# Two-layer transformer: feed-forward blocks, convolution and attention mixers, memory cross-attention

A Trainium2 kernel in Tile, and a series of changes to it. Each change is traced through the code, then its result is given.

The kernel keeps the residual stream in `x` and multiplies it by weights that `Stream` loads into `raw` chunks and splits into high and low parts in `whi` and `wlo`, eight weight tiles to a block. `Order` decides the order in which the code emits work: matmul fillers advance a modelled clock by their cost, and delayed tasks such as `sums`, `spread` and the evacuations are emitted once the clock has passed their time. TensorE accumulates into `acc` and `sc` PSUM tiles, `join` adds the two halves into a `w1` tile, and ScalarE and VectorE apply the norm scale, the gate and the next split. While `pe.kept` is set, `keep` and `ws.pin` hold the chosen instructions to program order; other ready work may be reordered as tile slots and data allow.

## The inputs

The reference program's inputs, by name, type and shape:

~~~text
x: float32 [1, 256, 1024]
mem: float32 [1, 256, 1024]
ffn1_norm: float32 [2, 1024]
ffn1_w_gate: float32 [2, 1024, 2816]
ffn1_w_up: float32 [2, 1024, 2816]
ffn1_w_down: float32 [2, 2816, 1024]
mix_norm: float32 [2, 1024]
ev_w_in: float32 [1, 1024, 2304]
ev_conv_w: float32 [1, 3, 512]
ev_sinks: float32 [1, 8]
ev_w_out: float32 [1, 1024, 1024]
od_w_in: float32 [1, 1024, 2048]
od_w_out: float32 [1, 1024, 1024]
rel_bias: float32 [32, 8]
xa_norm: float32 [2, 1024]
xa_w_q: float32 [2, 1024, 512]
xa_w_kv: float32 [2, 1024, 1024]
xa_w_o: float32 [2, 512, 1024]
mem_norm: float32 [1024]
ffn2_norm: float32 [2, 1024]
ffn2_w_gate: float32 [2, 1024, 2816]
ffn2_w_up: float32 [2, 1024, 2816]
ffn2_w_down: float32 [2, 2816, 1024]
final_norm: float32 [1024]
~~~

## The kernel

This version passes the check below. Parts that the changes do not touch are left out, as marked.

~~~python
import heapq
import math
from collections import deque
from contextlib import ExitStack
from itertools import chain
import numpy as np
import concourse.bacc as bacc
import concourse.bass as bass
import concourse.tile as tile
from concourse import mybir
from concourse.bass_utils import run_bass_kernel_spmd
from concourse.masks import make_identity
F32 = mybir.dt.float32
F32R = mybir.dt.float32r
AF = mybir.ActivationFunctionType
ALU = mybir.AluOpType
AX = mybir.AxisListType
PSUM = bass.MemoryType.PSUM
DRAM = bass.MemoryType.DRAM
P = 128
D = 1024
KT = D // P
S = 256
FF = 2816
FT = FF // P
DEPTH = 2
EPS = 1e-6
NEG = -1e30
BUCKETS = 32
MAX_DIST = 128
WINDOW = 128
WARM = 8
BLK = 8
CHUNK = 16
SIDE = 4
FIRST = KT * SIDE
STEP = S + SIDE * P
NTILES = 4 * (2 * KT * FT + FT * KT) + KT * 18 + KT * KT + KT * 16 + KT * KT + 2 * (KT * 12 + 4 * KT)
NORMS = ["ffn1_norm", "mix_norm", "xa_norm", "ffn2_norm"]
VCOL = {(n, l): (i * DEPTH + l) * KT for i, n in enumerate(NORMS) for l in range(DEPTH)}
VCOL["mem_norm"] = len(NORMS) * DEPTH * KT
VCOL["conv"] = VCOL["mem_norm"] + KT
VCOL["sinks"] = VCOL["conv"] + 3 * 4
NVEC = VCOL["sinks"] + 8
class Stream:
    AHEAD_BLOCKS = 4
    AHEAD_CHUNKS = 3
    BUFS = 5
    def __init__(self, nc, pool, first, src):
        self.nc, self.pool, self.first, self.src = nc, pool, first, src
        self.order = []
        self.raw, self.split = {}, {}
        self.n_loaded = FIRST // BLK
        self.n_split = 0
        self.due = deque()
        self.n_due = 0
        self.fine = False
        self.part = None
        self.ahead = 2
        self.pin = None
    def _raw(self):
        return self.pool.tile([P, CHUNK * P], F32, name="raw", bufs=4)
    def load_first(self, x, xT):
        rows = []
        for k in range(KT):
            if k % 2 == 0:
                t = self.raw[k // 2] = self._raw()
            o = k % 2 * STEP
            if k % 2 == 0 and k > 0:
                self.nc.sync.dma_start(x[:, k:k + 2], xT[:, k:k + 2])
            cuts = (0, S + P, STEP) if k == 0 else (0, STEP) if k == 1 else (S, STEP)
            for i, j in zip(cuts, cuts[1:]):
                (self.nc.scalar if k == 1 else self.nc.sync).dma_start(t[:, o + i:o + j], self.first[k][:, i:j])
            rows.append(t[:, o:o + S] if k < 2 else x[:, k])
        self.nc.sync.dma_start(x[:, :2], xT[:, :2])
        return rows
    def chunk_of(self, b):
        if b * BLK < FIRST:
            return b, (S, STEP + S)
        c, o = divmod(b * BLK - FIRST, CHUNK)
        return FIRST // BLK + c, (o * P, (o + BLK // 2) * P)
    def _load_to(self, n):
        while self.n_loaded < min(n, FIRST // BLK + (NTILES - FIRST) // CHUNK):
            c = self.n_loaded
            t = self.raw[c] = self._raw()
            self.nc.sync.dma_start(t, self.src[c - FIRST // BLK])
            self.n_loaded += 1
    def _due_to(self, n):
        while self.n_due < min(n, NTILES // BLK):
            self.due.append(self.n_due)
            self.n_due += 1
    def begin(self):
        b = self.due.popleft()
        c, (left, right) = self.chunk_of(b)
        self._load_to(c + 1)
        hi = self.pool.tile([P, BLK * P], F32R, name="whi", bufs=self.BUFS)
        lo = self.pool.tile([P, BLK * P], F32R, name="wlo", bufs=self.BUFS)
        self.split[b] = (hi, lo)
        self.split.pop(b - self.BUFS, None)
        self.n_split = b + 1
        return hi, lo, self.raw[c], left, right
    def piece(self, block, i, j):
        hi, lo, raw, left, right = block
        o = left + i * P if i < BLK // 2 else right + (i - BLK // 2) * P
        src, at = raw[:, o:o + (j - i) * P], slice(i * P, j * P)
        for ins in (self.nc.scalar.activation(hi[:, at], src, AF.Copy),
                    self.nc.vector.tensor_tensor(lo[:, at], src, hi[:, at].bitcast(F32), op=ALU.subtract)):
            if self.pin:
                self.pin(ins)
    def step(self):
        if self.part:
            self.piece(self.part, BLK // 2, BLK)
            self.part = None
        elif self.due:
            self.part = self.begin()
            self.piece(self.part, 0, BLK // 2)
    def fill(self):
        if self.part:
            self.step()
        if not self.due:
            return
        block = self.begin()
        cuts = (0, BLK // 2, BLK) if self.fine else (0, BLK)
        for i, j in zip(cuts, cuts[1:]):
            self.piece(block, i, j)
    def flush(self):
        while self.due or self.part:
            self.fill()
    def take(self, name, layer, row, col, n=1, rows=1):
        i = len(self.order)
        for k in range(n):
            at = k % 2 * P
            self.order.append((name, layer, row, col + k * P, 1) if n == 1 else
                              (name, layer, row, col + 2 * at + k // 2, 2) if rows == 1 else
                              (name, layer, row + at, col + k // 2, 2))
        b, o = divmod(i, BLK)
        assert o + n <= BLK and n in (1, 4)
        self._load_to(self.chunk_of(b)[0] + 1 + self.AHEAD_CHUNKS)
        self._due_to(b + 1 + self.ahead)
        while self.n_split <= b:
            self.fill()
        if self.part and self.n_split == b + 1 and o + n > BLK // 2:
            self.step()
        hi, lo = self.split[b]
        return hi[:, o * P:(o + n) * P], lo[:, o * P:(o + n) * P]
class Order:
    def __init__(self):
        self.t = 0.0
        self.tasks = []
        self.n = 0
        self.kept = False
    def after(self, delay, fn, cost):
        heapq.heappush(self.tasks, (self.t + delay, self.n, fn, cost))
        self.n += 1
    def run(self, fillers):
        fillers = deque(fillers)
        while self.tasks or fillers:
            if self.tasks and self.tasks[0][0] <= self.t:
                self._task()
                continue
            ready = fillers[0][0]() if fillers else math.inf
            if ready <= self.t or (fillers and not self.tasks):
                _, fn, cost = fillers.popleft()
                self.t = max(self.t, ready if ready < math.inf else self.t)
                self.t += cost
                fn()
            elif self.tasks and self.tasks[0][0] <= ready:
                self.t = self.tasks[0][0]
                self._task()
            else:
                self.t = ready
    def _task(self):
        _, _, fn, cost = heapq.heappop(self.tasks)
        self.t += cost
        fn()
def always():
    return 0.0
def paired(t):
    return t.rearrange("p (b a) -> p a b", b=2)
def halves(t):
    return t.rearrange("p (b a) -> p b a", b=2)
def unpaired(ps):
    return ps.rearrange("p (a b) -> p b a", b=2)
class Split:
    def __init__(self, t):
        v = t.rearrange("p (b m a) -> p b m a", b=2, m=2)
        self.v, self.hi, self.lo = v, v[:, :, 0], v[:, :, 1]
        self.both = paired(t)
        self.high, self.low = self.both[:, :P], self.both[:, P:]
def build(nc, tc, ctx, a):
    consts = ctx.enter_context(tc.tile_pool(name="consts", bufs=1))
    wpool = ctx.enter_context(tc.tile_pool(name="wpool", bufs=1))
    act = ctx.enter_context(tc.tile_pool(name="act", bufs=1))
    psum = ctx.enter_context(tc.tile_pool(name="psum", bufs=1, space=PSUM))
    dram = ctx.enter_context(tc.tile_pool(name="dram", bufs=1, space=DRAM))
    def acc_tile():
        return psum.tile([P, 512], F32, name="acc", bufs=4)
    def sc_tile():
        return psum.tile([P, 512], F32, name="sc", bufs=2)
    def tr_tile():
        return psum.tile([P, 512], F32, name="tr", bufs=2)
    def w1():
        return act.tile([P, S], F32, name="w1", bufs=8)
    def w2():
        return act.tile([P, 512], F32, name="w2", bufs=6)
    def p2():
        return act.tile([P, 512], F32R, name="p2", bufs=4)
    x = consts.tile([P, KT, S], F32, name="x")
    vecs = consts.tile([P, NVEC], F32, name="vecs")
    warm = consts.tile([P, P], F32, name="warm")
# ... lines 211 to 215 left out
    ident = consts.tile([P, P], F32, name="ident")
    make_identity(nc, ident)
    ones = consts.tile([P, 1], F32, name="ones")
    nc.gpsimd.memset(ones, 1.0)
    mhalf = consts.tile([P, 2], F32, name="mhalf")
    nc.gpsimd.memset(mhalf, -0.5)
    nc.scalar.activation(act.tile([P, 2], F32, name="ms", bufs=2), warm[:, :2], AF.Silu)
# ... lines 223 to 226 left out
    def col(key, k):
        c = VCOL[key] + k
        return vecs[:, c:c + 1]
    class Normed:
        pass
    def new_normed(key, name, n_bufs, keep=False):
        n = Normed()
        n.key = key
        n.x = [None] * KT
        n.name, n.n_bufs = name, n_bufs
        n.acc = None
        n.ready = False
        n.waiting = []
        n.keep = keep
        return n
    def normed_tile(n, k, src, stream=None):
        g = col(n.key, k)
        n.x[k] = x2 = Split(act.tile([P, 2 * S], F32R, name=n.name, bufs=n.n_bufs))
        nc.scalar.activation(x2.hi, halves(src), AF.Copy, scale=g)
        nc.vector.scalar_tensor_tensor(x2.lo, halves(src), g, x2.hi.bitcast(F32), op0=ALU.mult, op1=ALU.subtract)
        if stream is not None:
            squares(n, k, stream)
    def keep(ins):
        return tc.keep_in_program_order(ins) if pe.kept else ins
    def squares(n, k, stream, pairs=KT - 2):
        if k < pairs:
            if k % 2 == 0:
                return
            sq = w2()
            keep(nc.scalar.activation(sq, stream[:, k - 1:k + 1].rearrange("p k s -> p (k s)"), AF.Square))
            if k == 1:
                n.acc = sq
            else:
                keep(nc.vector.tensor_tensor(n.acc, n.acc, sq, op=ALU.add))
            if k == pairs - 1:
                two, n.acc = n.acc, act.tile([P, S], F32, name="sqacc", bufs=2)
                keep(nc.vector.tensor_tensor(n.acc, two[:, :S], two[:, S:], op=ALU.add))
        else:
            sq = act.tile([P, S], F32, name="sq", bufs=1)
            nc.scalar.activation(sq, stream[:, k], AF.Square)
            nc.vector.tensor_tensor(n.acc, n.acc, sq, op=ALU.add)
    def norm_scale(n, delay=2300, unpin=False, wide=True, turn=True):
        def sums():
            pt = tr_tile()
            ms = act.tile([P, 2], F32, name="ms", bufs=2)
            for t in range(2):
                part = n.acc[:, t * P:(t + 1) * P]
                if turn:
                    nc.tensor.transpose(pt[:, t * P:(t + 1) * P], part, ident)
                else:
                    keep(nc.tensor.matmul(pt[:, t:t + 1], part, ones, start=True, stop=True))
            if turn:
                nc.vector.tensor_reduce(ms, halves(pt[:, :S]), axis=AX.X, op=ALU.add)
            keep(nc.vector.tensor_scalar(ms, ms if turn else pt[:, :2], 1.0 / D, EPS, op0=ALU.mult, op1=ALU.add))
            n.rcol = act.tile([P, 2], F32, name="rcolm" if n.keep else "rcol", bufs=1 if n.keep else 2)
            nc.gpsimd.tensor_tensor(n.rcol, ms, mhalf, op=ALU.pow)
            pe.after(*((2900 if pe.kept else 2200, spread, 120) if wide else (1400, known, 0)))
        def spread():
            pt = tr_tile()
            for t in range(2):
                keep(nc.tensor.transpose(pt[:, t * P:(t + 1) * P], n.rcol[:, t:t + 1].to_broadcast([P, P]), ident))
            n.rbc = act.tile([P, S], F32, name="rbcm" if n.keep else "rbc", bufs=1 if n.keep else 2)
            keep(nc.scalar.activation(n.rbc, pt[:, :S], AF.Copy))
            known()
        def known():
            n.ready = True
            ws.fine = False
            if unpin and not pe.kept:
                ws.pin = None
            n.pending = len(n.waiting)
            for i, fn in enumerate(n.waiting):
                pe.after(i * 2000, fn, 0) if pe.kept else fn()
            n.waiting = []
        pe.after(delay, sums, 250)
    def when_scaled(n, fn):
        if n.ready:
            fn()
        else:
            n.waiting.append(fn)
    def mm(ps, w, x2, start, stop):
        keep(nc.tensor.matmul(ps, w[0], x2.both, start=start, stop=False))
        keep(nc.tensor.matmul(ps[:, :S], w[1], x2.high, start=False, stop=stop))
    def mm_narrow(ps, w, x2, start, stop):
        nc.tensor.matmul(ps[:, :S], w[0], x2.high, start=start, stop=False)
        nc.tensor.matmul(ps[:, :S], w[0], x2.low, start=False, stop=False)
        nc.tensor.matmul(ps[:, :S], w[1], x2.high, start=False, stop=stop)
    def join(out, ps):
        keep(nc.scalar.activation(halves(out), unpaired(ps[:, S:]), AF.Copy))
        keep(nc.vector.tensor_tensor(halves(out), unpaired(ps[:, :S]), halves(out), op=ALU.add))
        return out
    def group(name, layer, c, n, evac, scaled=True):
        cell = []
        def part(ks):
            def go():
                if ks[0] == 0:
                    cell.append(acc_tile())
                ps = cell[0]
                for k in ks:
                    mm_narrow(ps, ws.take(name, layer, k * P, c), n.x[k], k == 0, k == KT - 1)
                if ks[-1] == KT - 1:
                    src = unpaired(ps[:, :S])
                    if not scaled:
                        evac(src)
                        return
                    if not n.ready:
                        src = halves(w1())
                        nc.scalar.activation(src, unpaired(ps[:, :S]), AF.Copy)
                    when_scaled(n, lambda: evac(src))
            return always, go, len(ks) * 327
        return [part(range(4)), part(range(4, 8))]
    def group_tok(name, layer, c, n, evac):
        ps = []
        def part(ks):
            def go():
                if ks[0] == 0:
                    ps.extend(acc_tile() for _ in range(2))
                for k in ks:
                    wh, wl = (paired(w) for w in ws.take(name, layer, k * P, c, 4))
                    for t in range(2):
                        xh, xl = (n.x[k].v[:, t, h] for h in range(2))
                        nc.tensor.matmul(ps[t], xh, wh, start=k == 0, stop=False)
                        nc.tensor.matmul(ps[t], xh, wl, start=False, stop=False)
                        nc.tensor.matmul(ps[t], xl, wh, start=False, stop=k == KT - 1)
                if ks[-1] == KT - 1:
                    when_scaled(n, lambda: evac(ps))
            return always, go, len(ks) * 1300
        return [part(range(k, k + 2)) for k in range(0, KT, 2)]
    def add_to_x(j, part, nxt):
        nc.vector.tensor_tensor(halves(x[:, j]), part, halves(x[:, j]), op=ALU.add)
        normed_tile(nxt, j, x[:, j], x)
    def split_into(x2, src):
        nc.scalar.activation(x2.hi, src, AF.Copy)
        nc.vector.tensor_tensor(x2.lo, src, x2.hi.bitcast(F32), op=ALU.subtract)
        return x2
    def h_tile():
        return Split(act.tile([P, 2 * S], F32R, name="h", bufs=FT))
    def split_tile(src):
        return split_into(h_tile(), src)
    def split_all(parts):
        for hi, _, src in parts:
            nc.scalar.activation(hi, src, AF.Copy)
        for hi, lo, src in parts:
            nc.vector.tensor_tensor(lo, src, hi.bitcast(F32), op=ALU.subtract)
    def to_tokens(out):
        tok = dram.tile([S, D], F32, name="tok")
        to = tok.rearrange("(c i) (k p j) -> p k i c j", i=32, p=4, j=32)
        for k in range(0, KT, 2):
            t = act.tile([P, 2 * S], F32, name="q2", bufs=2)
            tc.keep_in_program_order(nc.vector.transpose(t, x[:, k:k + 2].rearrange("p k s -> p (k s)")))
            for p in range(4):
                for i in range(2):
                    tc.keep_in_program_order(nc.gpsimd.dma_start(
                        to[p, k + i], t[32 * p:32 * p + 32, i * S:(i + 1) * S].rearrange("i (c j) -> i c j", j=32)))
        nc.gpsimd.dma_start(out, tok.rearrange("(u q) f -> q u f", u=2))
    def ffn(which, layer, n, nxt, first=False, last=False):
        h = [None] * FT
        cur = {}
        def gates():
            for f in range(SIDE):
                cur[f, 0] = (acc_tile if f < SIDE // 2 else sc_tile)()
            for k in range(KT):
                for f in range(SIDE):
                    w = ws.take(f"{which}_w_gate", layer, k * P, f * P)
                    mm(cur[f, 0], w, n.x[k], k == 0, k == KT - 1)
            pe.kept, ws.pin = True, tc.keep_in_program_order
            ws.fill()
            for k in range(4):
                squares(n, k, x, KT)
            ws.fill()
            for f in range(SIDE):
                cur[f, 0] = join(w1(), cur[f, 0])
            ws._due_to(FIRST // BLK + 3)
            ws.fill()
            for k in range(4, KT):
                squares(n, k, x, KT)
        def gate_up(f, part, ks):
            def go():
                if ks[0] == 0:
                    cur[f, part] = acc_tile()
                ps = cur[f, part]
                w = f"{which}_w_{'up' if part else 'gate'}"
                for k in ks:
                    mm(ps, ws.take(w, layer, k * P, f * P), n.x[k], k == 0, k == KT - 1)
                if ks[-1] == KT - 1:
                    if pe.kept:
                        ws.flush()
                    cur[f, part] = join(w1(), ps)
                    if part == 1:
                        if n.ready and pe.kept:
                            n.pending += 1
                        when_scaled(n, lambda: evac(f, cur[f, 0], cur[f, 1]))
                    if not n.ready:
                        ws.flush()
            return always, go, len(ks) * 327
        def evac(f, g, u):
            if pe.kept:
                evac_steps(f, g, u)
                return
            nc.vector.tensor_tensor(g, g, n.rbc, op=ALU.mult)
            nc.scalar.activation(g, g, AF.Silu)
            ws.fill()
            nc.vector.tensor_tensor(u, g, u, op=ALU.mult)
            ws.fill()
            h[f] = split_tile(halves(u))
            ws.flush()
        def evac_steps(f, g, u):
            def gate():
                keep(nc.vector.tensor_tensor(g, g, n.rbc, op=ALU.mult))
                keep(nc.scalar.activation(g, g, AF.Silu))
                pe.after(1300, high, 0)
            def high():
                keep(nc.vector.tensor_tensor(u, g, u, op=ALU.mult))
                h[f] = h_tile()
                keep(nc.scalar.activation(h[f].hi, halves(u), AF.Copy))
                pe.after(1300, low, 0)
            def low():
                keep(nc.vector.tensor_tensor(h[f].lo, halves(u), h[f].hi.bitcast(F32), op=ALU.subtract))
                n.pending -= 1
                if not n.pending:
                    pe.kept, ws.pin, ws.ahead = False, None, ws.AHEAD_BLOCKS
            gate()
        def down(j):
            def go():
                ps = acc_tile()
                ws.fine = j == KT - 1
                for k in range(FT):
                    w = ws.take(f"{which}_w_down", layer, k * P, j * P)
                    (mm_narrow if ws.fine else mm)(ps, w, h[k], k == 0, k == FT - 1)
                t = w1()
                part = unpaired(ps[:, :S]) if ws.fine else halves(join(t, ps))
                nc.vector.scalar_tensor_tensor(halves(t), part, 0.5, halves(n.rbc), op0=ALU.mult, op1=ALU.mult)
                add_to_x(j, halves(t), nxt)
                ws.flush()
            return always, go, FT * 327
        def down_tok():
            late = 2 * (ws.BUFS - 1)
            half_r = act.tile([P, 2], F32, name="half_r", bufs=1)
            pe.after(30000, lambda: nc.vector.tensor_scalar(half_r, n.rcol, 0.5, None, op0=ALU.mult), 0)
            pss, got, mean = {}, {}, [EPS, EPS]
            def part(fs, *regions):
                c = regions[0][1] // 512
                def go():
                    for f in fs:
                        if (f, c) not in got:
                            got[f, c] = ws.take(f"{which}_w_down", layer, f * P, c * 512, 4)
                        for reg in regions:
                            u, c0, c1 = reg
                            if f == 0:
                                pss[reg] = (sc_tile if c == 1 and c1 - c0 == 512 else acc_tile)()[:, :c1 - c0]
                            ps = pss[reg]
                            wh, wl = (paired(w)[:, (c0 - c * 512) // 2:(c1 - c * 512) // 2] for w in got[f, c])
                            hh, hl = (h[f].v[:, u, m] for m in range(2))
                            nc.tensor.matmul(ps, hh, wh, start=f == 0, stop=False)
                            nc.tensor.matmul(ps, hh, wl, start=False, stop=False)
                            nc.tensor.matmul(ps, hl, wh, start=False, stop=f == FT - 1)
                    if fs[-1] == FT - 1:
                        for u, c0, c1 in regions:
                            evac_tok(u, slice(c0, c1), pss[u, c0, c1])
                return always, go, sum(len(fs) * (c1 - c0) * 654 // 512 for _, c0, c1 in regions)
            def evac_tok(u, at, ps):
                y = xtok[:, u, at]
                nc.vector.scalar_tensor_tensor(y, ps, half_r[:, u:u + 1], y, op0=ALU.mult, op1=ALU.add)
                ms = act.tile([P, 1], F32, name="mean", bufs=4)
                junk = w2()[:, :at.stop - at.start]
                nc.vector.tensor_tensor_reduce(junk, y, y, 1.0 / D, mean[u], ALU.mult, ALU.add, ms)
                mean[u] = ms
                if at.stop < D:
                    nc.gpsimd.tensor_tensor(y, y, gfin[:, at], op=ALU.mult)
                    return
                r = act.tile([P, 1], F32, name="rcol", bufs=2)
                nc.gpsimd.tensor_tensor(r, ms, mhalf[:, 0:1], op=ALU.pow)
                nc.vector.tensor_tensor(y, y, gfin[:, at], op=ALU.mult)
                out = a["out"][u * P:(u + 1) * P]
                cuts = (0, 384, 704, D)
                nc.scalar.activation(xtok[:, u, :cuts[1]], xtok[:, u, :cuts[1]], AF.Copy, scale=r)
                nc.scalar.dma_start(out[:, :cuts[1]], xtok[:, u, :cuts[1]])
                for i, j in zip(cuts[1:], cuts[2:]):
                    nc.vector.tensor_scalar(xtok[:, u, i:j], xtok[:, u, i:j], r, None, op0=ALU.mult)
                    nc.sync.dma_start(out[:, i:j], xtok[:, u, i:j])
            end = range(FT - late, FT)
            right = ((0, 512, D), (1, 512, 768), (1, 768, D))
            return [part(range(i, i + 2), (0, 0, 512), (1, 0, 512)) for i in range(0, FT, 2)] + [
                part(range(FT - late), *right)] + [part(end, reg) for reg in right]
        norm_scale(n, 16500 if first else 2300, unpin=True, turn=not first)
        parts = (range(4), range(4, KT))
        ups = [(always, gates, FIRST * 327)] if first else []
        ups += [gate_up(f, part, ks) for f in range(FT) for part in range(2) for ks in parts
                if not (first and part == 0 and f < SIDE)]
        if last:
            xtok = act.tile([P, 2, D], F32, name="bias", bufs=1)
            gfin = act.tile([P, D], F32, name="kT", bufs=1)
            src = a["final_norm"]
            nc.sync.dma_start(gfin, bass.AP(tensor=src.tensor, offset=src.offset, ap=[[0, P], [1, D]]))
            when_scaled(n, lambda: pe.after(6000, lambda: to_tokens(xtok), 0))
        pe.run(ups + (down_tok() if last else [down(j) for j in range(KT)]))
    def small(name):
        return act.tile([P, 2], F32, name=name, bufs=4)
    def normalize(pr, spans, den):
        inv = small("inv")
        nc.vector.reciprocal(inv, den)
        for t, (a0, a1) in enumerate(spans):
            nc.scalar.activation(pr[:, a0:a1], pr[:, a0:a1], AF.Copy, scale=inv[:, t:t + 1])
    CAUSAL = ((0, P), (P, 3 * P))
    FULL = ((0, S), (S, 2 * S))
    def softmax(pss, bias, sink):
        pr = w2()
        neg, den = small("neg"), small("den")
        for t, (a0, a1) in enumerate(CAUSAL):
            view = halves if len(pss[t].shape) == 3 else lambda v: v
            b = bias[:, :] if t else bias[:, P:]
            nc.vector.tensor_tensor_reduce(view(pr[:, a0:a1]), pss[t], view(b), -1.0,
                                           -NEG if sink is None else sink[1], ALU.add, ALU.min, neg[:, t:t + 1])
        for t, (a0, a1) in enumerate(CAUSAL):
            nc.scalar.activation(pr[:, a0:a1], pr[:, a0:a1], AF.Exp, bias=neg[:, t:t + 1], scale=-1.0,
# ... lines 541 to 550 left out
    def q2_tile():
        return Split(act.tile([P, 2 * S], F32R, name="q2", bufs=2))
# ... lines 553 to 650 left out
    def attend_causal(q, k2, bias, prs):
        def go_scores():
            q2 = split_into(q2_tile(), halves(q))
            ps = sc_tile()
            for t, (out, kh, kl) in enumerate(((ps[:, :P], k2.hi[:, 0], k2.lo[:, 0]), (ps[:, P:3 * P], k2.high, k2.low))):
                qh, ql = (q2.v[:, t, m] for m in range(2))
                nc.tensor.matmul(out, qh, kh, start=True, stop=False)
                nc.tensor.matmul(out, qh, kl, start=False, stop=False)
                nc.tensor.matmul(out, ql, kh, start=False, stop=True)
            prs.append(softmax([ps[:, :P], unpaired(ps[:, P:3 * P])], bias, None))
        pe.after(1400, go_scores, 680)
    def attend_two(q, k2, v2, biases, sinks, done):
        state = {}
        def go_scores():
            q2 = split_into(q2_tile(), halves(q))
            both = [sc_tile(), sc_tile()]
            for t in range(2):
                ps = both[t][:, :(t + 1) * S]
                kh, kl = (paired(k)[:, :(t + 1) * P] for k in k2)
                qh, ql = (q2.v[:, t, m] for m in range(2))
                nc.tensor.matmul(ps, qh, kh, start=True, stop=False)
                nc.tensor.matmul(ps, qh, kl, start=False, stop=False)
                nc.tensor.matmul(ps, ql, kh, start=False, stop=True)
            state["p"] = [softmax([ps[:, :(t + 1) * S].rearrange("p (k s) -> p s k", s=2)[:, s] for t, ps in enumerate(both)],
                                  biases[s], sinks[s]) for s in range(2)]
            weigh_two(state["p"], v2, store, 5600)
        def store(out):
            x2 = h_tile()
            parts = [(slice(64 * s, 64 * s + 64), out[64 * s:64 * s + 64, s]) for s in range(2)]
            split_all([(x2.hi[r], x2.lo[r], halves(src)) for r, src in parts])
            done(x2)
        pe.after(1400, go_scores, 1000)
    def out_proj(name, layer, o, nxt, early):
        n_k = len(o)
        fillers = []
        for js, cuts in ((range(0, 4), (0, *early, n_k)), (range(4, 8), (0, n_k))):
            ps = {}
            for part, j in [(range(*cut), j) for cut in zip(cuts, cuts[1:]) for j in js]:
                def ready(part=part):
                    got = [o[k] for k in part]
                    return math.inf if any(g is None for g in got) else max(g[1] for g in got)
                def go(j=j, part=part, ps=ps):
                    if part[0] == 0:
                        ps[j] = acc_tile()
                    for k in part:
                        mm_narrow(ps[j], ws.take(name, layer, k * P, j * P), o[k][0], k == 0, k == n_k - 1)
                    if part[-1] == n_k - 1:
                        add_to_x(j, unpaired(ps[j][:, :S]), nxt)
                        ws.flush()
                fillers.append((ready, go, len(part) * 327))
        return fillers
    line = dram.tile([2, 8, 384], F32, name="line")
    dists = dram.tile([2, P, 8, 384], F32, name="dists")
    def make_bias(behind):
        t = act.tile([8, 768 + BUCKETS + 1], F32, name="kT", bufs=1)
        by, tab = t[:, :768], t[:, 768:]
        nc.gpsimd.tensor_copy(tab[:, :1], behind[:8, :1])
        nc.gpsimd.dma_start(tab, a["table"])
        w, near = 384, S - BUCKETS // 2
        for col, i, j in runs():
            if i < near:
                nc.gpsimd.tensor_copy(by[:, w + i:w + j], tab[:, col:col + 1].to_broadcast([8, j - i]))
        nc.gpsimd.tensor_copy(by[:, w + near:w + S], tab[:, BUCKETS // 2:BUCKETS])
        for i, j in ((0, S - WINDOW), (w + S, w + 384)):
            nc.gpsimd.tensor_copy(by[:, i:j], tab[:, BUCKETS:].to_broadcast([8, j - i]))
# ... lines 716 to 720 left out
    def load_bias(which):
        t = act.tile([P, 8, 256], F32, name="bias", bufs=1)
        nc.gpsimd.dma_start(t, bass.AP(tensor=dists.tensor, offset=dists.offset + which * P * 8 * 384 + 127,
                                       ap=[[8 * 384 - 1, P], [384, 8], [1, 256]]))
        return t
    made = {}
    def k_groups(name, layer, c, n, k2):
        def evac(h):
            def fn(t):
                k = w1()
                nc.vector.tensor_tensor(halves(k), t, halves(n.rbc), op=ALU.mult)
                split_into(k2[h], halves(k))
            return fn
        return [f for h in range(4) for f in group(name, layer, c + h * P, n, evac(h))]
    def v_group(name, layer, c, n, vh, vl):
        def evac(pss):
            for t, ps in enumerate(pss):
                r = n.rcol[:, t:t + 1]
                nc.scalar.activation(vh[:, t], ps, AF.Copy, scale=r)
                nc.vector.scalar_tensor_tensor(vl[:, t], ps, r, vh[:, t].bitcast(F32), op0=ALU.mult, op1=ALU.subtract)
        return group_tok(name, layer, c, n, evac)
# ... lines 742 to 744 left out
        def evac(t):
            r = mn.rcol[:, t:t + 1]
            nc.scalar.activation(vh[:, t, at], ps[t], AF.Copy, scale=r)
            nc.vector.scalar_tensor_tensor(vl[:, t, at], ps[t], r, vh[:, t, at].bitcast(F32), op0=ALU.mult, op1=ALU.subtract)
        def part(k0):
            def go():
                if k0 == 0:
                    ps.extend(acc_tile()[:, :S] for _ in range(2))
                w = [[paired(w) for w in ws.take("xa_w_kv", layer, k * P, 512 + half * S, 4, 2)] for k in (k0, k0 + 2)]
                for t in range(2):
                    for k in range(k0, k0 + 4):
                        xh, xl = (mn.x[k].v[:, t, m] for m in range(2))
                        wh, wl = (w[:, k % 2 * P:(k % 2 + 1) * P] for w in w[(k - k0) // 2])
                        nc.tensor.matmul(ps[t], xh, wh, start=k == 0, stop=False)
                        nc.tensor.matmul(ps[t], xh, wl, start=False, stop=False)
                        nc.tensor.matmul(ps[t], xl, wh, start=False, stop=k == KT - 1)
                    if k0 + 4 == KT:
                        evac(t)
                if k0 + 4 == KT:
                    made[layer, half] = pe.t + 1300
            return always, go, 8 * 3 * 112
        return [part(0), part(4)]
    def collector(o, i):
        def done(t):
            o[i] = (t, pe.t + 900)
        return done
    def kv2_tiles():
        k = act.tile([P, 4 * S], F32R, name="kT", bufs=1)
        for s in range(4):
            r = slice(64 * (1 - s % 2), 64 * (1 - s % 2) + 64)
            nc.gpsimd.memset(k[r, s * S:(s + 1) * S].bitcast(F32), 0.0)
        v = act.tile([P, 2 * S], F32R, name="v", bufs=1)
        return (k[:, :2 * S], k[:, 2 * S:]), (v[:, :S], v[:, S:])
    def even_mixer(n, nxt, bias, sinks, kv2, extra):
        k2, v2 = kv2
        o = [None] * 8
        def evac_k(t):
            kT = w1()
            nc.vector.tensor_tensor(halves(kT), t, halves(n.rbc), op=ALU.mult)
            for s in range(2):
                r, at = slice(64 * s, 64 * s + 64), slice(s * S, (s + 1) * S)
                nc.scalar.activation(k2[0][r, at], kT[r], AF.Copy)
                nc.vector.tensor_tensor(k2[1][r, at], kT[r], k2[0][r, at].bitcast(F32), op=ALU.subtract)
# ... lines 788 to 790 left out
            def go():
                pt = tr_tile()
                for i in range(2):
                    nc.tensor.transpose(pt[:, i * P:(i + 1) * P], vT[:, i * P:(i + 1) * P], ident)
                nc.scalar.activation(v2[0], pt[:, :S], AF.Copy)
                nc.vector.tensor_tensor(v2[1], pt[:, :S], v2[0].bitcast(F32), op=ALU.subtract)
            pe.after(800, go, 150)
        def evac_q(i):
            def fn(t):
                q = w1()
                nc.vector.scalar_tensor_tensor(halves(q), t, 64 ** -0.5, halves(n.rbc), op0=ALU.mult, op1=ALU.mult)
                attend_two(q, k2, lambda t: [v[:, t * P:(t + 1) * P] for v in v2], [bias[:, i], bias[:, i + 4]],
                           [[t[:, h:h + 1] for t in sinks] for h in (i, i + 4)], collector(o, 4 + i))
            return fn
        conv = {}
        def evac_c(c):
            def fn(t):
                conv[c] = act.tile([P, S], F32, name="cg", bufs=1)
                nc.scalar.activation(halves(conv[c]), t, AF.Copy)
            return fn
        def square_scale():
            n.rsq = act.tile([P, S], F32, name="sq", bufs=1)
            nc.scalar.activation(n.rsq, n.rbc, AF.Square)
        def evac_u(c):
            def fn(t):
                u = w1()
                nc.vector.tensor_tensor(halves(u), t, halves(n.rsq), op=ALU.mult)
                cv = act.tile([P, S + 2], F32, name="cv", bufs=2)
                nc.gpsimd.memset(cv[:, :2], 0.0)
                nc.gpsimd.tensor_tensor(cv[:, 2:], u, conv[c], op=ALU.mult)
                conv[c] = cv
            return fn
        def evac_b(c):
            def fn(t):
                cv = conv[c]
                taps = [col("conv", j * 4 + c) for j in range(3)]
                b = w1()
                nc.vector.tensor_tensor(halves(b), t, halves(n.rbc), op=ALU.mult)
                y = w1()
                nc.scalar.activation(y, cv[:, :S], AF.Copy, scale=taps[0])
                nc.vector.scalar_tensor_tensor(y, cv[:, 1:S + 1], taps[1], y, op0=ALU.mult, op1=ALU.add)
                nc.vector.scalar_tensor_tensor(y, cv[:, 2:S + 2], taps[2], y, op0=ALU.mult, op1=ALU.add)
                nc.vector.tensor_tensor(y, y, b, op=ALU.mult)
                collector(o, c)(split_tile(halves(y)))
                ws.flush()
            return fn
        W = "ev_w_in"
# ... lines 838 to 846 left out
    def odd_mixer(n, nxt, bias, extra):
        k2 = [h_tile() for _ in range(4)]
        vh, vl = (act.tile([P, 2, 512], F32R, name=name, bufs=1) for name in ("kT", "v"))
        o = [None] * 8
        prs = [[] for _ in range(4)]
        def evac_q(h):
            c, s = divmod(h, 2)
            def store(out):
                tiles = [h_tile() for _ in range(2)]
                split_all([(t.hi, t.lo, halves(out[:, i])) for i, t in enumerate(tiles)])
                for i, t in enumerate(tiles):
                    collector(o, 2 * c + i)(t)
            def fn(t):
                q = w1()
                nc.vector.scalar_tensor_tensor(halves(q), t, 128 ** -0.5, halves(n.rbc), op0=ALU.mult, op1=ALU.mult)
                attend_causal(q, k2[c], bias[:, h], prs[c])
                if s == 1:
                    weigh_two(prs[c], lambda t: [v[:, t, c * P:(c + 1) * P] for v in (vh, vl)], store, 6600)
            return fn
        W = "od_w_in"
# ... lines 867 to 871 left out
    def memory(layer, n, nxt, k2):
        o = [None] * 4
        v2 = act.tile([P, 2, 2, 512], F32R, name="bias", bufs=1)
        def scale():
            n.rs = small("rs")
            nc.vector.tensor_scalar(n.rs, n.rcol, 128 ** -0.5, None, op0=ALU.mult)
        def evac_q(h):
            def fn(t):
                at = slice(h * P, (h + 1) * P)
                attend_all(n, split_into(q2_tile(), t), k2[h], lambda u: (v2[:, 0, u, at], v2[:, 1, u, at]),
                           lambda: made.get((layer, h // 2), math.inf), collector(o, h))
                ws.step()
            return fn
        when_scaled(n, scale)
        norm_scale(n, wide=False)
        ws.pin = tc.keep_in_program_order
        f = [group("xa_w_q", layer, h * P, n, evac_q(h), scaled=False) for h in range(4)]
        v = [mem_v_group(layer, i, v2[:, 0], v2[:, 1]) for i in range(2)]
        pe.run(f[0] + f[1] + v[0] + f[2] + f[3] + v[1] + out_proj("xa_w_o", layer, o, nxt, (2, 3)))
    xn = lambda key: new_normed(key, "x", KT)
    n = xn(("ffn1_norm", 0))
    ws._due_to(ws.AHEAD_BLOCKS)
    for k in range(KT):
        normed_tile(n, k, first_rows[k])
        if k % 2 == 0:
            block = ws.begin()
        cuts = (0, 1, SIDE) if k == 0 else (0, SIDE)
        for i, j in zip(cuts, cuts[1:]):
            ws.piece(block, k % 2 * SIDE + i, k % 2 * SIDE + j)
    ws._load_to(ws.n_loaded + 1)
    nxt = xn(("mix_norm", 0))
    early = {}
    nsinks = consts.tile([P, 8], F32, name="nsinks")
    def biases():
        nc.vector.tensor_scalar(nsinks, vecs[:, VCOL["sinks"]:VCOL["sinks"] + 8], -1.0, None, op0=ALU.mult)
        make_bias(n.rbc)
        early["bias"] = load_bias(0)
    mn = new_normed("mem_norm", "h", FT, keep=True)
    def load_mem():
        mem = wpool.tile([P, KT, S], F32, name="raw", bufs=4)
        nc.sync.dma_start(mem, a["memT"])
        return mem
    def mem_scale():
        mem = load_mem()
        for k in range(KT):
            squares(mn, k, mem)
        norm_scale(mn, 30000)
    pe.after(30000, biases, 0)
    pe.after(60000, mem_scale, 0)
    ffn("ffn1", 0, n, nxt, first=True)
    bias, sinks = early["bias"], (vecs[:, VCOL["sinks"]:VCOL["sinks"] + 8], nsinks)
    def mem_keys(layer):
        k2 = act.tile([P, 4, 2 * S], F32R, name="k2", bufs=1)
        keys[layer] = [Split(k2[:, h]) for h in range(4)]
        pe.after(9000, lambda: [normed_tile(mn, k, m[:, k]) for m in [load_mem()] for k in range(KT)], 0)
        return k_groups("xa_w_kv", layer, 0, mn, keys[layer])
    keys = {}
# ... lines 929 to 953 left out
def tokens_last(m):
    return np.ascontiguousarray(m.reshape(S, KT, P).transpose(2, 1, 0))
def kernel(**inputs):
# ... lines 957 to 960 left out
    a = {k: nc.dram_tensor(f"in_{k}", s, F32, kind="ExternalInput").ap() for k, s in shapes.items()}
    a["out"] = nc.dram_tensor("out", (S, D), F32, kind="ExternalOutput").ap()
# ... lines 963 to 999 left out
~~~

## The check

Each version is built for the chip and then run in the instruction-level simulator with its race detector on. The run must end, and the outputs must be finite and agree with the reference within bounds. A version can fail by a data race (a PSUM bank conflict among them), a semaphore race, a deadlock, NaN or inf, wrong values, a read of memory that it has not written, or a refusal by the build. The simulator fills memory that was never written with NaN and refuses most reads of bytes that still belong to an earlier tile. Tile gives a tile its slot at its first write; tiles of one tag take their slots in the order in which the code first writes them, while other ready work may be reordered; a deadlock over slots is found when the kernel is built.

## Change 1, to the kernel above

~~~diff
--- before.py
+++ after.py
@@ -436,7 +436,7 @@
                 pe.after(1300, high, 0)
             def high():
                 keep(nc.vector.tensor_tensor(u, g, u, op=ALU.mult))
-                h[f] = h_tile()
+                h[f] = Split(act.tile([P, 2 * S], F32R, name="h", bufs=FT))
                 keep(nc.scalar.activation(h[f].hi, halves(u), AF.Copy))
                 pe.after(1300, low, 0)
             def low():
@@ -507,7 +507,7 @@
             right = ((0, 512, D), (1, 512, 768), (1, 768, D))
             return [part(range(i, i + 2), (0, 0, 512), (1, 0, 512)) for i in range(0, FT, 2)] + [
                 part(range(FT - late), *right)] + [part(end, reg) for reg in right]
-        norm_scale(n, 16500 if first else 2300, unpin=True, turn=not first)
+        norm_scale(n, 17300 if first else 2300, unpin=True, turn=not first)
         parts = (range(4), range(4, KT))
         ups = [(always, gates, FIRST * 327)] if first else []
         ups += [gate_up(f, part, ks) for f in range(FT) for part in range(2) for ks in parts
~~~

The change spells out the body of `h_tile()` inline in `high`, and raises the delay that `ffn` passes to `norm_scale` for the first block from 16500 to 17300. Two things are to be checked: whether the inline tile still shares the `h` tag's `FT` slots, and whether every pinned `join` into a reused `w1` slot is still emitted after the `high` or `low` that last reads that slot.

`high` now calls `act.tile([P, 2 * S], F32R, name="h", bufs=FT)` inside `Split`. Pool, name, shape and count are those of `h_tile`, so the tag keeps its 22 slots and this place holds.

`gates` costs 32 × 327 = 10464 and each `gate_up` filler 1308, so f=2's first up half ends at 17004. The 17300 task is not due; the second half ends at 18312, `sums` ends at 18562, and `spread` is due at 21462. f=3 ends at 21178, so f=4's first gate half runs to 22486 and `spread` ends at 22606. There f=0's `gate()` queues `high` for 23906. `run` takes f=4's second gate half first, and it emits `join` at 23914, ahead of `high`.

That `join` needs a ninth `w1`; eight are held by the gates and ups of f=0 to 3. The first to come free, f=0's gate, is last read by `keep(nc.vector.tensor_tensor(u, g, u, op=ALU.mult))` in `high`, pinned behind `join`. `join` waits for the slot, the slot for `high`, and `high` for `join`.

Verdict: it deadlocks.

Result: the version deadlocked.

~~~text
DeadlockException: Deadlock detected!
Tile cv_2844 (needed by I-2845, InstMemset from kernel.py::819) is waiting for a slot of tag 'cv' (without tag= or offset=, a tile's tag is its name) of pool 'act' (bufs=2); all of that tag's slots are held by cv_2626, cv_2738.
Tile raw_545 (needed by I-546, InstDMACopy from kernel.py::86) is waiting for a slot of tag 'raw' (without tag= or offset=, a tile's tag is its name) of pool 'wpool' (bufs=4); all of that tag's slots are held by raw_276, raw_322, raw_379, raw_447.
Tile w1_408 (needed by I-409, InstActivation from kernel.py::314) is waiting for a slot of tag 'w1' (without tag= or offset=, a tile's tag is its name) of pool 'act' (bufs=8); all of that tag's slots are held by w1_251, w1_254, w1_257, w1_260, w1_294, w1_318, w1_344, w1_375.
[cut]
~~~

## Change 2, to the kernel above

This one passes the check and is taken as given; a later change starts from it.

~~~diff
--- before.py
+++ after.py
@@ -408,20 +408,13 @@
                 for k in ks:
                     mm(ps, ws.take(w, layer, k * P, f * P), n.x[k], k == 0, k == KT - 1)
                 if ks[-1] == KT - 1:
-                    if pe.kept:
-                        ws.flush()
                     cur[f, part] = join(w1(), ps)
                     if part == 1:
-                        if n.ready and pe.kept:
-                            n.pending += 1
                         when_scaled(n, lambda: evac(f, cur[f, 0], cur[f, 1]))
                     if not n.ready:
                         ws.flush()
             return always, go, len(ks) * 327
         def evac(f, g, u):
-            if pe.kept:
-                evac_steps(f, g, u)
-                return
             nc.vector.tensor_tensor(g, g, n.rbc, op=ALU.mult)
             nc.scalar.activation(g, g, AF.Silu)
             ws.fill()
~~~

## Change 3, on top of change 2

~~~diff
--- before.py
+++ after.py
@@ -284,18 +284,17 @@
         def spread():
             pt = tr_tile()
             for t in range(2):
-                keep(nc.tensor.transpose(pt[:, t * P:(t + 1) * P], n.rcol[:, t:t + 1].to_broadcast([P, P]), ident))
+                nc.tensor.transpose(pt[:, t * P:(t + 1) * P], n.rcol[:, t:t + 1].to_broadcast([P, P]), ident)
             n.rbc = act.tile([P, S], F32, name="rbcm" if n.keep else "rbc", bufs=1 if n.keep else 2)
-            keep(nc.scalar.activation(n.rbc, pt[:, :S], AF.Copy))
+            nc.scalar.activation(n.rbc, pt[:, :S], AF.Copy)
             known()
         def known():
             n.ready = True
             ws.fine = False
-            if unpin and not pe.kept:
+            if unpin:
                 ws.pin = None
-            n.pending = len(n.waiting)
-            for i, fn in enumerate(n.waiting):
-                pe.after(i * 2000, fn, 0) if pe.kept else fn()
+            for fn in n.waiting:
+                fn()
             n.waiting = []
         pe.after(delay, sums, 250)
     def when_scaled(n, fn):
@@ -395,7 +394,6 @@
             ws.fill()
             for f in range(SIDE):
                 cur[f, 0] = join(w1(), cur[f, 0])
-            ws._due_to(FIRST // BLK + 3)
             ws.fill()
             for k in range(4, KT):
                 squares(n, k, x, KT)
@@ -408,6 +406,8 @@
                 for k in ks:
                     mm(ps, ws.take(w, layer, k * P, f * P), n.x[k], k == 0, k == KT - 1)
                 if ks[-1] == KT - 1:
+                    if pe.kept:
+                        ws.flush()
                     cur[f, part] = join(w1(), ps)
                     if part == 1:
                         when_scaled(n, lambda: evac(f, cur[f, 0], cur[f, 1]))
@@ -422,22 +422,6 @@
             ws.fill()
             h[f] = split_tile(halves(u))
             ws.flush()
-        def evac_steps(f, g, u):
-            def gate():
-                keep(nc.vector.tensor_tensor(g, g, n.rbc, op=ALU.mult))
-                keep(nc.scalar.activation(g, g, AF.Silu))
-                pe.after(1300, high, 0)
-            def high():
-                keep(nc.vector.tensor_tensor(u, g, u, op=ALU.mult))
-                h[f] = h_tile()
-                keep(nc.scalar.activation(h[f].hi, halves(u), AF.Copy))
-                pe.after(1300, low, 0)
-            def low():
-                keep(nc.vector.tensor_tensor(h[f].lo, halves(u), h[f].hi.bitcast(F32), op=ALU.subtract))
-                n.pending -= 1
-                if not n.pending:
-                    pe.kept, ws.pin, ws.ahead = False, None, ws.AHEAD_BLOCKS
-            gate()
         def down(j):
             def go():
                 ps = acc_tile()
@@ -500,7 +484,7 @@
             right = ((0, 512, D), (1, 512, 768), (1, 768, D))
             return [part(range(i, i + 2), (0, 0, 512), (1, 0, 512)) for i in range(0, FT, 2)] + [
                 part(range(FT - late), *right)] + [part(end, reg) for reg in right]
-        norm_scale(n, 16500 if first else 2300, unpin=True, turn=not first)
+        norm_scale(n, 17300 if first else 2300, unpin=True, turn=not first)
         parts = (range(4), range(4, KT))
         ups = [(always, gates, FIRST * 327)] if first else []
         ups += [gate_up(f, part, ks) for f in range(FT) for part in range(2) for ks in parts
~~~

The change deletes `evac_steps`, unpins `spread`, lets `known` clear `ws.pin` and call its waiters at once, adds a `ws.flush()` before `join`, drops a `_due_to`, and lengthens the first delay. Two things are to be checked: whether each still-pinned `join` gets a `w1` slot from an `evac` emitted before it, and whether each block begun gets `whi` and `wlo` slots whose readers are already emitted.

`gates` ends at 10464 and each filler adds 1308, so the 17300 task is emitted after f=2's second up half, at 18312. `sums` ends at 18562, and `spread`, due at 21462, ends at 22606, after f=4's first gate half. The joins of f=0 to 3 hold all eight `w1` slots. `for fn in n.waiting:` emits four whole `evac` bodies at that moment, each down to `split_tile(halves(u))`. The ninth `join`, pinned, comes at 23914 and so follows the last readers of all eight tiles. From f=4 on, `evac` runs in the same filler as the up's `join`.

Blocks 0 to 3 are begun before `ffn`. Taking blocks 2 and 3 makes blocks 4 and 5 due; two `ws.fill()` calls begin them, block 4 in the fifth slot and block 5 in block 0's, and the third finds nothing due. Afterwards `ahead` is 2, so `ws.flush()`, including the one before `join`, reaches at most block b+2. With `BUFS = 5` that block takes the slots of b−3, whose matmuls were emitted right after their takes. No pinned piece waits for a later instruction. `pe.kept` stays set, so later squares and joins are pinned too: `mem_scale`, at 60538, takes chunk 13's `raw` slot, whose blocks 22 and 23 were flushed while blocks 20 and 21 were taken, and `down` reads its `w1` tile in the filler that joins it.

Verdict: it passes the check.

Result: the version passed the check.

## Change 4, to the kernel above

~~~diff
--- before.py
+++ after.py
@@ -295,7 +295,7 @@
                 ws.pin = None
             n.pending = len(n.waiting)
             for i, fn in enumerate(n.waiting):
-                pe.after(i * 2000, fn, 0) if pe.kept else fn()
+                pe.after(i * 2620, fn, 0) if pe.kept else fn()
             n.waiting = []
         pe.after(delay, sums, 250)
     def when_scaled(n, fn):
@@ -436,7 +436,7 @@
                 pe.after(1300, high, 0)
             def high():
                 keep(nc.vector.tensor_tensor(u, g, u, op=ALU.mult))
-                h[f] = h_tile()
+                h[f] = Split(act.tile([P, 2 * S], F32R, name="h", bufs=FT))
                 keep(nc.scalar.activation(h[f].hi, halves(u), AF.Copy))
                 pe.after(1300, low, 0)
             def low():
@@ -507,7 +507,7 @@
             right = ((0, 512, D), (1, 512, 768), (1, 768, D))
             return [part(range(i, i + 2), (0, 0, 512), (1, 0, 512)) for i in range(0, FT, 2)] + [
                 part(range(FT - late), *right)] + [part(end, reg) for reg in right]
-        norm_scale(n, 16500 if first else 2300, unpin=True, turn=not first)
+        norm_scale(n, 17300 if first else 2300, unpin=True, turn=not first)
         parts = (range(4), range(4, KT))
         ups = [(always, gates, FIRST * 327)] if first else []
         ups += [gate_up(f, part, ks) for f in range(FT) for part in range(2) for ks in parts
~~~

The change widens the spacing of waiting calls in `known` from 2000 to 2620, inlines `h_tile()` in `high`, and raises the first `norm_scale` delay to 17300. Two things are to be checked: whether `n.pending` reaches zero only after the last `low`, and whether each pinned `join` that reuses a `w1` slot is emitted after the `high` or `low` that last reads it.

`known` sets `n.pending` to the 4 waiters at once. Every up filler that finds `n.ready and pe.kept` adds 1 before it calls `evac`, and each `low` subtracts 1. The count therefore reaches zero only at the `low` of the last counted evacuation, whether the spacing is 2000 or 2620. The inline tile keeps the name `h` and `FT` slots.

`gates` ends at 10464 and a filler adds 1308. f=2's first up half ends at 17004, before 17300, so `sums` runs after the second half and ends at 18562. `spread` is due at 21462, past f=3's end at 21178; f=4's first gate half goes ahead, and `spread` ends at 22606. The first waiter has spacing 0: its `gate()` runs there and queues `high` for 23906. The next filler moves the clock to 23914 and emits `join` before `run` looks at `high`.

This is the ninth `w1`, with the eight slots held by f=0 to 3. f=0's gate is freed only by the pinned multiply in `high`, which must follow the pinned `join`; `join` waits for that slot. The circle is closed.

Verdict: it deadlocks.

Result: the version deadlocked.

~~~text
DeadlockException: Deadlock detected!
Tile cv_2844 (needed by I-2845, InstMemset from kernel.py::819) is waiting for a slot of tag 'cv' (without tag= or offset=, a tile's tag is its name) of pool 'act' (bufs=2); all of that tag's slots are held by cv_2626, cv_2738.
Tile raw_541 (needed by I-542, InstDMACopy from kernel.py::86) is waiting for a slot of tag 'raw' (without tag= or offset=, a tile's tag is its name) of pool 'wpool' (bufs=4); all of that tag's slots are held by raw_276, raw_322, raw_379, raw_444.
Tile w1_408 (needed by I-409, InstActivation from kernel.py::314) is waiting for a slot of tag 'w1' (without tag= or offset=, a tile's tag is its name) of pool 'act' (bufs=8); all of that tag's slots are held by w1_251, w1_254, w1_257, w1_260, w1_294, w1_318, w1_344, w1_375.
[cut]
~~~

## Change 5, to the kernel above

~~~diff
--- before.py
+++ after.py
@@ -66,13 +66,10 @@
             if k % 2 == 0:
                 t = self.raw[k // 2] = self._raw()
             o = k % 2 * STEP
-            if k % 2 == 0 and k > 0:
-                self.nc.sync.dma_start(x[:, k:k + 2], xT[:, k:k + 2])
-            cuts = (0, S + P, STEP) if k == 0 else (0, STEP) if k == 1 else (S, STEP)
+            cuts = (0, S + P, STEP) if k == 0 else (0, STEP)
             for i, j in zip(cuts, cuts[1:]):
                 (self.nc.scalar if k == 1 else self.nc.sync).dma_start(t[:, o + i:o + j], self.first[k][:, i:j])
-            rows.append(t[:, o:o + S] if k < 2 else x[:, k])
-        self.nc.sync.dma_start(x[:, :2], xT[:, :2])
+            rows.append(t[:, o:o + S])
         return rows
     def chunk_of(self, b):
         if b * BLK < FIRST:
@@ -136,7 +133,7 @@
         b, o = divmod(i, BLK)
         assert o + n <= BLK and n in (1, 4)
         self._load_to(self.chunk_of(b)[0] + 1 + self.AHEAD_CHUNKS)
-        self._due_to(b + 1 + self.ahead)
+        self._due_to(b + 1 + self.AHEAD_BLOCKS)
         while self.n_split <= b:
             self.fill()
         if self.part and self.n_split == b + 1 and o + n > BLK // 2:
~~~

The change makes `load_first` take every row from the `raw` tiles, dropping its transfers from `xT` into `x`, and makes `take` use `AHEAD_BLOCKS` in place of `ahead`. Two things are to be checked: whether `x` holds the input before `squares` and `add_to_x` read it, and whether each block begun early gets `whi` and `wlo` slots whose matmuls are already emitted.

The removed lines of `load_first` copied `xT[:, k:k + 2]` into `x` for k=2, 4 and 6, and `xT[:, :2]` into `x[:, :2]`. The rows now lie in `raw`, 256 columns at `o`, and `normed_tile` reads them there, so `n.x` and the gate matmuls are right if `first[k]` carries its row for every k, as it does for k=0 and 1. But `gates` still calls `squares(n, k, x, KT)`. At k=1 that emits a ScalarE `Square` over `stream[:, k - 1:k + 1]`, which is `x[:, 0:2]`. The other printed writer of `x` is `add_to_x`, which first runs in `down`, needs `n.rbc` from these very squares, and itself reads `x` first. The `Square` thus reads memory that nothing has written. A chip would also get wrong values: the norm and the residual would both rest on stale bytes.

At `take`, `AHEAD_BLOCKS` is 4, so taking block b makes blocks up to b+4 due. With `BUFS = 5`, block b+4 uses the slots of block b−1, all of whose matmuls the first `ffn` emits before block b is taken; after block 3, the three `ws.fill()` calls begin blocks 4, 5 and 6. This place holds, and the fault is the unfilled `x`.

Verdict: it reads memory that it has not written, or goes out of bounds.

Result: the version read memory that it had not written, or went out of bounds.

~~~text
RuntimeError: Attempt to read data for sbuf tensor x_69 (id: 6) accessed memory that's uninitialized
~~~
